# A change to a kernel

A Trainium2 kernel in Tile. Each change is traced through the code before it is run; then its result is given, and at the end why.

## The inputs

From the reference program:

~~~python
D_MODEL = 1024
BATCH = 1
SEQ = 1024
DEPTH = 1
GRID_W = 64
CTX_LEN = 256
D_BRANCH = D_MODEL // 2
NA_HEAD_DIM = 64
NA_HEADS = D_BRANCH // NA_HEAD_DIM
WIN_ROWS = 8
WIN_COLS = 16
Q_COLS = 16
BAND_COLS = min(Q_COLS + WIN_COLS, GRID_W)
SHORT_CONV_W = 3
CONF_CONV_W = 31
N_BRANCH = 3
EPS = 1e-6
NEG_INF = -1e30
A_Q = 0 * D_BRANCH
A_K = 1 * D_BRANCH
A_V = 2 * D_BRANCH
A_Z = 3 * D_BRANCH
B_B = 4 * D_BRANCH
B_C = 5 * D_BRANCH
B_V = 6 * D_BRANCH
B_Z = 7 * D_BRANCH
C_GLU = 8 * D_BRANCH
C_Z = 10 * D_BRANCH
GATES = 11 * D_BRANCH
D_IN = GATES + N_BRANCH * D_MODEL
kernel_name = 'hybrid_na_shortconv_conformer_dit'
_drawn_inputs = setup_inputs
def setup_inputs(seed: int = 0) -> dict:
    key = jax.random.key(seed)
    ks = jax.random.split(key, 20)
    def nrm(k, shape, scale):
        return jax.random.normal(k, shape, jnp.float32) * scale
    return {
        'x': nrm(ks[0], (BATCH, SEQ, D_MODEL), 1.0),
        'c': nrm(ks[1], (BATCH, D_MODEL), 1.0),
        'ctx': nrm(ks[2], (BATCH, CTX_LEN, D_MODEL), 1.0),
        'c_ctx': nrm(ks[3], (D_MODEL,), 1.0),
        'norm_g': 1.0 + nrm(ks[4], (DEPTH, D_MODEL), 0.05),
        'w_ada': nrm(ks[5], (DEPTH, D_MODEL, 3 * D_MODEL), D_MODEL ** -0.5),
        'b_ada': nrm(ks[6], (DEPTH, 3 * D_MODEL), 0.02),
        'w_in': nrm(ks[7], (DEPTH, D_MODEL, D_IN), D_MODEL ** -0.5),
        'q_norm_g': 1.0 + nrm(ks[8], (DEPTH, NA_HEAD_DIM), 0.05),
        'k_norm_g': 1.0 + nrm(ks[9], (DEPTH, NA_HEAD_DIM), 0.05),
        'rpb': nrm(ks[10], (DEPTH, NA_HEADS, 2 * WIN_ROWS - 1, 2 * WIN_COLS - 1), 0.1),
        'conv_short_w': nrm(ks[11], (DEPTH, SHORT_CONV_W, D_BRANCH), SHORT_CONV_W ** -0.5),
        'conv_conf_w': nrm(ks[12], (DEPTH, CONF_CONV_W, D_BRANCH), CONF_CONV_W ** -0.5),
        'conv_conf_b': nrm(ks[13], (DEPTH, D_BRANCH), 0.02),
        'ln_conf_g': 1.0 + nrm(ks[14], (DEPTH, D_BRANCH), 0.05),
        'ln_conf_b': nrm(ks[15], (DEPTH, D_BRANCH), 0.02),
        'w_out_a': nrm(ks[16], (DEPTH, D_BRANCH, D_MODEL), D_BRANCH ** -0.5),
        'w_out_b': nrm(ks[17], (DEPTH, D_BRANCH, D_MODEL), D_BRANCH ** -0.5),
        'w_out_c': nrm(ks[18], (DEPTH, D_BRANCH, D_MODEL), D_BRANCH ** -0.5),
        'w_o': nrm(ks[19], (DEPTH, D_MODEL, D_MODEL), D_MODEL ** -0.5),
    }
def setup_inputs(seed=0):
    import zlib
    import numpy as np
    out = dict(_drawn_inputs(seed))
    spreads = {}
    factors = {'ctx': 3.369,
     'q_norm_g': 8.0,
     'k_norm_g': 8.0,
     'rpb': 49.503,
     'conv_conf_b': 8.0,
     'ln_conf_g': 7.172,
     'ln_conf_b': 27.228}
    for name, (base, spread) in spreads.items():
        noise = np.random.default_rng([zlib.crc32(name.encode()), seed]).standard_normal(out[name].shape)
        drawn = base * np.exp(spread * noise) if base else spread * noise
        out[name] = __import__('jax').numpy.asarray(drawn.astype(out[name].dtype))
    for name, factor in factors.items():
        out[name] = (out[name] * factor).astype(out[name].dtype)
    return out
~~~

## The kernel

This version passes the check below.

~~~python
from contextlib import ExitStack
import concourse.bass as bass
import concourse.tile as tile
from concourse import mybir
from concourse._compat import with_exitstack
from concourse.masks import make_identity
F32 = mybir.dt.float32
F32R = mybir.dt.float32r
BF16 = mybir.dt.bfloat16
AF = mybir.ActivationFunctionType
ALU = mybir.AluOpType
AX = mybir.AxisListType
PSUM = bass.MemoryType.PSUM
DRAM = bass.MemoryType.DRAM
P = 128
D = 1024
KT = 8
S = 1024
L = 256
EPS = 1e-6
HD = 64
IMG_W = 48
TYPE_OFF = (0, 288, 672)
MASK_N = 960
@with_exitstack
def tile_hybrid(ctx: ExitStack, tc, x, xT, cx, cond, crow, ng, w_ada, w_gate, b_ada, wqkv, wz,
                wout, wo, qg, kg, rpbs, mask, cs, cf, cfb, lng, lnb, out, dbg=None):
    nc = tc.nc
    pe, act, dve, pool = nc.tensor, nc.scalar, nc.vector, nc.gpsimd
    cst = ctx.enter_context(tc.tile_pool(name="cst", bufs=1))
    hp_pool = ctx.enter_context(tc.tile_pool(name="hT", bufs=1))
    wp = ctx.enter_context(tc.tile_pool(name="w", bufs=9))
    dram = ctx.enter_context(tc.tile_pool(name="dram", bufs=1, space=DRAM))
    mctx = ExitStack()
    ps_m = mctx.enter_context(tc.tile_pool(name="ps_m", bufs=3, space=PSUM))
    ident = cst.tile([P, P], F32, name="ident")
    make_identity(nc, ident)
    half_neg = cst.tile([P, 8], F32, name="half_neg")
    pool.memset(half_neg, -0.5)
    def const(src, shape, name):
        t = cst.tile(shape, F32, name=name)
        nc.sync.dma_start(t, src)
        return t
    cond_t = const(cond, [P, KT, 2], "cond_t")
    ng_t = const(ng, [P, KT], "ng_t")
    b_t = const(b_ada, [P, 24], "b_t")
    qg_t = const(qg, [P, 1], "qg_t")
    kg_t = const(kg, [P, 1], "kg_t")
    def rsqrt_mean(dst, ss, n, k):
        pool.tensor_scalar(out=dst, in0=ss, scalar1=1.0 / n, scalar2=EPS, op0=ALU.mult, op1=ALU.add)
        pool.tensor_tensor(out=dst, in0=dst, in1=half_neg[:, :k], op=ALU.pow)
    def split_chunk(src, n, lo_eng):
        raw = wp.tile([P, 384], F32, tag="wr", name="wr", bufs=3)
        nc.sync.dma_start(raw[:, :n], src)
        hi = wp.tile([P, 384], F32R, tag="wh", name="wh")
        act.copy(hi[:, :n], raw[:, :n])
        lo = wp.tile([P, 384], F32R, tag="wl", name="wl")
        lo_eng.tensor_tensor(out=lo[:, :n], in0=raw[:, :n], in1=hi[:, :n].bitcast(F32), op=ALU.subtract)
        return hi, lo
    def load_w(src, kts, lo_eng):
        parts = []
        for k0 in range(0, kts, 3):
            n = min(3, kts - k0)
            hi, lo = split_chunk(src[:, k0 * P : (k0 + n) * P], n * P, lo_eng)
            for i in range(n):
                parts.append((hi[:, i * P : (i + 1) * P], lo[:, i * P : (i + 1) * P]))
        return parts
    def mm3(ps, terms):
        n = len(terms)
        for i, (ah, al, bh, bl) in enumerate(terms):
            pe.matmul(ps, ah, bh, start=i == 0, stop=False)
            pe.matmul(ps, ah, bl, start=False, stop=False)
            pe.matmul(ps, al, bh, start=False, stop=i == n - 1)
    def qkv_weights(hp):
        return [split_chunk(wqkv[hp, :, k * 384 : (k + 1) * 384], 384, (dve, pool)[k % 2]) for k in range(KT)]
    vd = [dram.tile([S, P], F32, name=f"vd{i}") for i in range(4)]
    yad = [dram.tile([P, S], F32, name=f"yad{i}") for i in range(4)]
    ud = [dram.tile([P, S], F32, name=f"ud{i}") for i in range(4)]
    zad = [dram.tile([P, S], F32, name=f"zad{i}") for i in range(4)]
    ZA, BG, CG, BV, BZ, CA, CGL, CZ, GT = 0, 4, 8, 12, 16, 20, 24, 28, 32
    B512 = [slice(0, 512), slice(512, 1024)]
    state = {}
    qg8 = cst.tile([P, 1], F32, name="qg8")
    dve.tensor_scalar(out=qg8, in0=qg_t, scalar1=HD ** -0.5, scalar2=None, op0=ALU.mult)
    kgn = cst.tile([P, 1], F32, name="kgn")
    dve.tensor_scalar(out=kgn, in0=kg_t, scalar1=-1.0, scalar2=None, op0=ALU.mult)
    def qkv(hp, w=None):
        w = w or qkv_weights(hp)
        qT = a1.tile([P, S], F32, tag="qT", name="qT")
        kT = a1.tile([P, 8, P], F32, tag="kT", name="kT")
        kcT = a1.tile([P, L], F32, tag="kcT", name="kcT")
        tms = []
        for t in range(8):
            ps = ps_m.tile([P, 512], F32, tag="m", name="ps")
            sl = slice(t * P, (t + 1) * P)
            mm3(ps[:, :384], [(hh[k][:, sl], hl[k][:, sl], w[k][0], w[k][1]) for k in range(KT)])
            tm = a1.tile([P, 256], F32, tag="tm", name="tm", bufs=6)
            norm(ps[:, :256], tm, 4)
            vt = a1.tile([P, P], F32, tag="vt", name="vt", bufs=2)
            act.copy(vt, ps[:, 256:384])
            nc.scalar.dma_start(vd[hp][sl, :], vt)
            tms.append(tm)
            if t % 4 == 3:
                hf = t // 4
                ps = ps_m.tile([P, 512], F32, tag="m", name="psq")
                v = ps.rearrange("p (b r c) -> p r b c", b=4, r=8, c=16)
                for i in range(4):
                    pe.transpose(out=v[:, 2 * i : 2 * i + 2], in_=tms[i][:, :P], identity=ident)
                act.activation(qT[:, hf * 512 : hf * 512 + 512], ps, AF.Identity, scale=qg8)
                ps = ps_m.tile([P, 512], F32, tag="m", name="psk")
                v = ps.rearrange("p (j r c) -> p r j c", j=8, r=8, c=8)
                for i in range(4):
                    pe.transpose(out=v[:, 2 * i : 2 * i + 2], in_=tms[i][:, P:], identity=ident)
                act.activation(kT[:, :, hf * HD : hf * HD + HD], ps.rearrange("p (j n) -> p j n", j=8), AF.Identity, scale=kgn)
                tms = []
        vb = a1.tile([P, 8, P], F32, tag="vb", name="vb")
        vsrc = vd[hp].rearrange("(r j c) d -> j r c d", r=16, j=8, c=8)
        for j in range(8):
            nc.sync.dma_start(vb[:, j, :], vsrc[j])
        vc = [a1.tile([P, 2, P], F32R, tag=f"vc{h}", name="vc") for h in range(2)]
        psc = [ps_m.tile([P, 512], F32, tag="m", name="psc") for t in range(2)]
        for k in range(KT):
            if k % 2 == 0:
                cht = a1.tile([P, 2, 2 * L], F32R, tag="cht", name="cht", bufs=2)
                nc.sync.dma_start(cht.bitcast(F32), chd[k : k + 2].rearrange("k p n -> p k n"))
            wh, wl = w[k][0][:, 128:384], w[k][1][:, 128:384]
            for t in range(2):
                o = psc[t][:, :256]
                a, b = cht[:, k % 2, t * P : t * P + P], cht[:, k % 2, L + t * P : L + t * P + P]
                pe.matmul(o, a, wh, start=k == 0, stop=False)
                pe.matmul(o, a, wl, start=False, stop=False)
                pe.matmul(o, b, wh, start=False, stop=k == KT - 1)
        pst_ = ps_m.tile([P, 512], F32, tag="m", name="pskc")
        for t in range(2):
            tm = a1.tile([P, 256], F32, tag="tm", name="tmc", bufs=6)
            norm(psc[t][:, :P], tm[:, :P], 2)
            pe.transpose(out=pst_[:, t * P : (t + 1) * P], in_=tm[:, :P], identity=ident)
            act.copy(tm[:, P:], psc[t][:, P:256])
            for h in range(2):
                hs = slice(h * HD, h * HD + HD)
                hi, lo = vc[h][:, t, hs], vc[h][:, t, HD - h * HD : P - h * HD]
                src = tm[:, P + h * HD : P + h * HD + HD]
                act.copy(hi, src)
                pool.tensor_tensor(out=lo, in0=src, in1=hi.bitcast(F32), op=ALU.subtract)
        act.activation(kcT, pst_[:, :L], AF.Identity, scale=kgn)
        state[hp] = (qT, kT, kcT, vb, vc)
    def norm(ps, dst, n):
        sq = a1.tile([P, 256], F32, tag="sqh", name="sqh", bufs=1)
        act.activation(sq[:, : n * HD], ps, AF.Square)
        ss = a1.tile([P, 4], F32, tag="ssh", name="ssh", bufs=3)
        dve.tensor_reduce(out=ss[:, :n], in_=sq[:, : n * HD].rearrange("p (h d) -> p h d", d=HD), axis=AX.X, op=ALU.add)
        rsqrt_mean(ss[:, :n], ss[:, :n], HD, n)
        dve.tensor_tensor(out=dst.rearrange("p (h d) -> p h d", d=HD), in0=ps.rearrange("p (h d) -> p h d", d=HD),
                          in1=ss[:, :n].rearrange("p (h o) -> p h o", o=1).broadcast_to([P, n, HD]), op=ALU.mult)
    hh = [hp_pool.tile([P, S], F32R, name=f"hh{k}") for k in range(KT)]
    hl = [hp_pool.tile([P, S], F32R, name=f"hl{k}") for k in range(KT)]
    rp = ctx.enter_context(tc.tile_pool(name="rp", bufs=6, side="right"))
    chd = dram.tile([KT, P, 2 * L], F32, name="chd")
    def tmp(name="tmp"):
        return rp.tile([P, 512], F32, tag="tmp", name=name)
    a1ctx = ExitStack()
    a1 = a1ctx.enter_context(tc.tile_pool(name="a1", bufs=1))
    A_t = cst.tile([P, KT, 2], F32, name="A_t")
    B_t = cst.tile([P, KT, 2], F32, name="B_t")
    with tc.tile_pool(name="st", bufs=1) as st, tc.tile_pool(name="ps_t", bufs=1, space=PSUM) as pst:
        sig = st.tile([P, KT, 2], F32, name="sig")
        sc_t = st.tile([P, KT, 2], F32, name="sc_t")
        s4 = st.tile([P, KT, 4], F32, name="s4")
        s4r = st.tile([P, KT, 4], F32R, name="s4r")
        act.activation(sig, cond_t, AF.Sigmoid)
        pool.memset(s4, 0.0)
        dve.tensor_tensor(out=sc_t, in0=cond_t, in1=sig, op=ALU.mult)
        dve.tensor_copy(s4[:, :, 0::2], sc_t)
        dve.tensor_copy(s4r[:, :, 0::2], sc_t)
        dve.tensor_tensor(out=s4r[:, :, 1::2], in0=sc_t, in1=s4r[:, :, 0::2].bitcast(F32), op=ALU.subtract)
        def ada(col0):
            pr = [pst.tile([4, 512], F32, tag=f"ada{b}", name=f"ada{b}") for b in range(2)]
            for k in range(KT):
                w = st.tile([P, D], F32, tag="wada", name="wada", bufs=6)
                nc.sync.dma_start(w, w_ada[k, :, col0 : col0 + D])
                if k % 8 == 7:
                    for b in range(2):
                        pe.matmul(pr[b], s4[:, k, :], w[:, b * 512 : (b + 1) * 512], start=False, stop=True)
                else:
                    for b in range(2):
                        sl = slice(b * 512, (b + 1) * 512)
                        wh = st.tile([P, 512], F32R, tag="wadah", name="wadah", bufs=2)
                        act.copy(wh, w[:, sl])
                        wl = st.tile([P, 512], F32R, tag="wadal", name="wadal", bufs=2)
                        dve.tensor_tensor(out=wl, in0=w[:, sl], in1=wh.bitcast(F32), op=ALU.subtract)
                        pe.matmul(pr[b], s4r[:, k, :], wh, start=k == 0, stop=False)
                        pe.matmul(pr[b], s4r[:, k, :], wl, start=False, stop=False)
            row = [tmp("row")[:4] for b in range(2)]
            act.copy(row[0], pr[0])
            dve.tensor_copy(row[1], pr[1])
            pt = pst.tile([P, KT, 4], F32, tag="adat", name="adat")
            for k in range(KT):
                pe.transpose(out=pt[:, k, :], in_=row[k // 4][:, k % 4 * P : k % 4 * P + P], identity=ident[:4, :4])
            return pt
        def bcast2(t):
            return t.rearrange("p (k o) -> p k o", o=1).broadcast_to([P, KT, 2])
        def load_rows(src, t):
            xt = st.tile([P, D], F32, tag="xt", name="xt", bufs=5)
            nc.sync.dma_start(xt, src[t * P : (t + 1) * P, :])
            return xt
        def normed(xt):
            sq = st.tile([P, D], BF16, tag="sq", name="sq")
            ss = st.tile([P, 1], F32, tag="ss", name="ss", bufs=2)
            act.activation(sq, xt, AF.Square, accum_out=ss)
            rs = st.tile([P, 1], F32, tag="rs", name="rs", bufs=2)
            rsqrt_mean(rs, ss, D, 1)
            dve.tensor_scalar(out=xt, in0=xt, scalar1=rs, scalar2=None, op0=ALU.mult)
            return xt
        def modulated(tiles, i, his, los, t0):
            n = len(tiles) * P
            xs = []
            for k in range(KT):
                pt = pst.tile([P, 512], F32, tag="xT", name="xT_ps", bufs=2)
                for j, xt in enumerate(tiles):
                    pe.transpose(out=pt[:, j * P : (j + 1) * P], in_=xt[:, k * P : (k + 1) * P], identity=ident)
                xh = st.tile([P, 512], F32, tag="xh", name="xh", bufs=9)
                if k % 2:
                    act.activation(xh[:, :n], pt[:, :n], AF.Identity, scale=A_t[:, k, i : i + 1])
                else:
                    dve.tensor_scalar(out=xh[:, :n], in0=pt[:, :n], scalar1=A_t[:, k, i : i + 1], scalar2=None, op0=ALU.mult)
                xs.append(xh)
            step = P if t0 == 0 and i == 0 else n
            for a, b in ((0, step), (step, n)):
                if a == b:
                    continue
                for k in range(KT):
                    sl = slice(t0 * P + a, t0 * P + b)
                    if his is None:
                        cht = st.tile([P, 2 * L], F32R, tag="chs", name="chs", bufs=3)
                        hi, lo = cht[:, :L], cht[:, L:]
                    else:
                        hi, lo = his[k][:, sl], los[k][:, sl]
                    act.activation(hi, xs[k][:, a:b], AF.Identity, bias=B_t[:, k, i : i + 1])
                    dve.scalar_tensor_tensor(out=lo, in0=xs[k][:, a:b], scalar=B_t[:, k, i : i + 1],
                                             in1=hi.bitcast(F32), op0=ALU.add, op1=ALU.subtract)
                    if his is None:
                        nc.sync.dma_start(chd[k], cht.bitcast(F32))
        x0 = [load_rows(x, t) for t in range(4)]
        for xt in x0:
            normed(xt)
        pa = ada(D)
        t1 = st.tile([P, KT, 2], F32, name="t1")
        dve.tensor_tensor(out=t1, in0=pa[:, :, 0::2], in1=bcast2(b_t[:, 8:16]), op=ALU.add)
        dve.tensor_tensor(out=t1, in0=pa[:, :, 1::2], in1=t1, op=ALU.add)
        dve.scalar_tensor_tensor(out=A_t, in0=t1, scalar=1.0, in1=bcast2(ng_t), op0=ALU.add, op1=ALU.mult)
        pb = ada(0)
        dve.tensor_tensor(out=B_t, in0=pb[:, :, 0::2], in1=bcast2(b_t[:, 0:8]), op=ALU.add)
        dve.tensor_tensor(out=B_t, in0=pb[:, :, 1::2], in1=B_t, op=ALU.add)
        modulated(x0, 0, hh, hl, 0)
        w0 = qkv_weights(0)
        x1 = [normed(load_rows(x, t)) for t in range(4, 8)]
        modulated(x1, 0, hh, hl, 4)
        xc = [normed(load_rows(cx, t)) for t in range(2)]
        modulated(xc, 1, None, None, 0)
        qkv(0, w0)
    with tc.tile_pool(name="at", bufs=1, reuse_waits="tile") as at, \
            tc.tile_pool(name="ps_s", bufs=1, space=PSUM) as ps_s, \
            tc.tile_pool(name="ps_p", bufs=2, space=PSUM) as ps_p:
        mk = []
        for hf in range(2):
            m = at.tile([P, MASK_N], BF16, name=f"mk{hf}")
            for i in range(3):
                o, n = TYPE_OFF[i], (288, 384, 288)[i]
                mt_ = at.tile([P, 384], F32, tag="bias", name="mt_", bufs=3)
                nc.sync.dma_start(mt_[:, :n], mask[hf, :, o : o + n])
                act.copy(m[:, o : o + n], mt_[:, :n])
            mk.append(m)
        pbuf = []
        for i in range(4):
            t = at.tile([P, 768], F32, name=f"pbuf{i}")
            pad = t[:, :512].rearrange("p (j m) -> p j m", j=4)
            pool.memset(pad[:, :, 96:] if i % 2 == 0 else pad[:, :, :32], 0.0)
            pbuf.append(t)
        def stacks(hp, h):
            qT, kT, kcT, vb, vc = state[hp]
            hs = slice(h * HD, h * HD + HD)
            os = slice(HD - h * HD, P - h * HD)
            qd = at.tile([P, S], F32R, tag=f"qd{h}", name="qd")
            ql = at.tile([P, S], F32R, tag=f"ql{h}", name="ql")
            ks = at.tile([P, 8, P], F32R, tag=f"ks{h}", name="ks")
            kc = at.tile([P, L], F32R, tag=f"kc{h}", name="kc")
            vs = at.tile([P, 8, P], F32R, tag=f"vs{h}", name="vs")
            dve.tensor_copy(qd[hs], qT[hs])
            dve.tensor_copy(qd[os], qT[hs])
            dve.tensor_tensor(out=ql[hs], in0=qT[hs], in1=qd[hs].bitcast(F32), op=ALU.subtract)
            act.copy(kc[hs], kcT[hs])
            dve.tensor_tensor(out=kc[os], in0=kcT[hs], in1=kc[hs].bitcast(F32), op=ALU.subtract)
            act.copy(ks[hs], kT[hs])
            dve.tensor_tensor(out=ks[os], in0=kT[hs], in1=ks[hs].bitcast(F32), op=ALU.subtract)
            act.copy(vs[:, :, hs], vb[:, :, hs])
            pool.tensor_tensor(out=vs[:, :, os], in0=vb[:, :, hs], in1=vs[:, :, hs].bitcast(F32), op=ALU.subtract)
            return qd, ql, ks, kc, vs, vc[h]
        def attend(hp):
            ya = at.tile([P, 16, 64], F32, tag="ya", name="ya", bufs=1)
            for h in range(2):
                head = 2 * hp + h
                qd, ql, ks, kc, vs, vc = stacks(hp, h)
                hs = slice(h * HD, h * HD + HD)
                os = slice(HD - h * HD, P - h * HD)
                vt = []
                for hf in range(2):
                    v = at.tile([P, 12, IMG_W], F32, tag="vimg", name="vimg", bufs=3)
                    nc.sync.dma_start(v, rpbs[head, :, 4 - 4 * hf : 16 - 4 * hf])
                    vt.append(v)
                for cb in range(4):
                    j0, j1 = max(0, 2 * cb - 1), min(8, 2 * cb + 3)
                    n = j1 - j0
                    ty = (0, 1, 1, 2)[cb]
                    jj = j0 - (2 * cb - 1)
                    pts = []
                    for hf in range(2):
                        bias = at.tile([P, 384], F32, tag="bias", name="bias", bufs=3)
                        bv = bias[:, : n * 96].rearrange("p (j r c) -> p j r c", j=n, r=12)
                        iv = vt[hf][:, :, jj * 8 : (jj + n) * 8].rearrange("p r (j c) -> p j r c", j=n)
                        mv = mk[hf][:, TYPE_OFF[ty] : TYPE_OFF[ty] + n * 96].rearrange("p (j r c) -> p j r c", j=n, r=12)
                        pool.tensor_tensor(out=bv, in0=mv, in1=iv, op=ALU.subtract)
                        sl = ps_s.tile([P, 512], F32, tag="sl", name="sl")
                        sc = ps_s.tile([P, 512], F32, tag="sc", name="sc")
                        qs = slice(hf * 512 + cb * P, hf * 512 + cb * P + P)
                        rs = slice(hf * 32, hf * 32 + 96)
                        slv = sl[:, : n * 96].rearrange("p (j m) -> p j m", j=n)
                        pe.matmul(sc[:, :L], qd[:, qs], kc, start=True, stop=False)
                        pe.matmul(sc[:, :L], ql[hs, qs], kc[hs], start=False, stop=True)
                        pe.matmul(slv, qd[:, qs], ks[:, j0:j1, rs], start=True, stop=False)
                        pe.matmul(slv, ql[hs, qs], ks[hs, j0:j1, rs], start=False, stop=True)
                        mn = at.tile([P, 4], F32, tag="mn", name="mn", bufs=4)
                        dve.tensor_reduce(out=mn[:, 0:1], in_=sc[:, :L], axis=AX.X, op=ALU.min)
                        pt = pbuf[(cb % 2) * 2 + hf]
                        pl = pt[:, :512].rearrange("p (j m) -> p j m", j=4)[:, :n, rs]
                        dve.tensor_tensor_reduce(pl, slv, bias[:, : n * 96].rearrange("p (j m) -> p j m", j=n),
                                                 1.0, mn[:, 0:1], ALU.add, ALU.min, mn[:, 1:2])
                        act.activation(pt[:, 512:768], sc[:, :L], AF.Exp, bias=mn[:, 1:2], scale=-1.0, accum_out=mn[:, 2:3])
                        act.activation(pl, pl, AF.Exp, bias=mn[:, 1:2], scale=-1.0, accum_out=mn[:, 3:4])
                        dve.tensor_tensor(out=mn[:, 0:1], in0=mn[:, 2:3], in1=mn[:, 3:4], op=ALU.add)
                        dve.reciprocal(out=mn[:, 0:1], in_=mn[:, 0:1])
                        dve.tensor_scalar(out=pl, in0=pl, scalar1=mn[:, 0:1], scalar2=None, op0=ALU.mult)
                        dve.tensor_scalar(out=pt[:, 512:768], in0=pt[:, 512:768], scalar1=mn[:, 0:1], scalar2=None, op0=ALU.mult)
                        pts.append(pt)
                    chunks = [(c * P, vs[:, j0 + c, :]) for c in range(n)] + [(512 + t * P, vc[:, t, :]) for t in range(2)]
                    py = ps_s.tile([P, 512], F32, tag="py", name="py")
                    for g in range(0, n + 2, 2):
                        m = min(2, n + 2 - g)
                        pp = ps_p.tile([P, 512], F32, tag="pp", name="pp")
                        for c in range(m):
                            o = chunks[g + c][0]
                            for hf in range(2):
                                pe.transpose(out=pp[:, c * 256 + hf * P : c * 256 + hf * P + P],
                                             in_=pts[hf][:, o : o + P], identity=ident)
                        ph = at.tile([P, 512], F32R, tag="ph", name="ph", bufs=3)
                        act.copy(ph[:, : m * 256], pp[:, : m * 256])
                        plo = at.tile([P, 512], F32R, tag="plo", name="plo", bufs=3)
                        dve.tensor_tensor(out=plo[:, : m * 256], in0=pp[:, : m * 256], in1=ph[:, : m * 256].bitcast(F32), op=ALU.subtract)
                        for c in range(m):
                            a = chunks[g + c][1]
                            cs_ = slice(c * 256, c * 256 + 256)
                            pe.matmul(py[:, :256], a, ph[:, cs_], start=g + c == 0, stop=False)
                            pe.matmul(py[:, :256], a, plo[:, cs_], start=False, stop=g + c == n + 1)
                    yl = at.tile([P, 256], F32, tag="yl", name="yl", bufs=2)
                    act.copy(yl[hs], py[os, :256])
                    dve.tensor_tensor(out=ya[hs, :, cb * 16 : cb * 16 + 16],
                                      in0=py[hs, :256].rearrange("p (r c) -> p r c", c=16),
                                      in1=yl[hs].rearrange("p (r c) -> p r c", c=16), op=ALU.add)
            nc.sync.dma_start(yad[hp], ya.rearrange("p r c -> p (r c)"))
        def glu(i):
            sg = []
            w = load_w(wz[CGL + i], KT, pool)
            for b in range(2):
                ps = ps_m.tile([P, 512], F32, tag="m", name="gps")
                mm3(ps, [(w[k][0], w[k][1], hh[k][:, B512[b]], hl[k][:, B512[b]]) for k in range(KT)])
                t = tmp("flt")
                act.activation(t, ps, AF.Sigmoid)
                sg.append(t)
            w = load_w(wz[CA + i], KT, pool)
            for b in range(2):
                ps = ps_m.tile([P, 512], F32, tag="m", name="aps")
                mm3(ps, [(w[k][0], w[k][1], hh[k][:, B512[b]], hl[k][:, B512[b]]) for k in range(KT)])
                dve.tensor_tensor(out=sg[b], in0=ps, in1=sg[b], op=ALU.mult)
                nc.sync.dma_start(ud[i][:, B512[b]], sg[b])
        def za(i):
            w = load_w(wz[ZA + i], KT, pool)
            for b in range(2):
                ps = ps_m.tile([P, 512], F32, tag="m", name="zaps")
                mm3(ps, [(w[k][0], w[k][1], hh[k][:, B512[b]], hl[k][:, B512[b]]) for k in range(KT)])
                t = tmp("flt")
                act.activation(t, ps, AF.Sigmoid)
                dve.tensor_tensor(out=t, in0=ps, in1=t, op=ALU.mult)
                nc.sync.dma_start(zad[i][:, B512[b]], t)
        for hp in range(4):
            attend(hp)
            if hp < 3:
                qkv(hp + 1)
            glu(hp)
        for i in range(4):
            za(i)
        ahead = {}
        for dm in range(2):
            w = load_w(wz[GT + dm], KT, pool)
            ahead[0, dm] = []
            for b in range(2):
                ps = ps_m.tile([P, 512], F32, tag="m", name="gps")
                mm3(ps, [(w[k][0], w[k][1], hh[k][:, B512[b]], hl[k][:, B512[b]]) for k in range(KT)])
                t = tmp("gsig")
                act.activation(t, ps, AF.Sigmoid)
                ahead[0, dm].append(t)
    mctx.close()
    a1ctx.close()
    bp = ctx.enter_context(tc.tile_pool(name="bp", bufs=1, reuse_waits="tile"))
    ps_x = ctx.enter_context(tc.tile_pool(name="ps_x", bufs=8, space=PSUM, reuse_waits="tile"))
    cnt = [0]
    def zproj(ct):
        w = load_w(wz[ct], KT, pool if ct % 2 else dve)
        banks = []
        for b in range(2):
            ps = ps_x.tile([P, 512], F32, tag="x", name="zps")
            sl = slice(b * 512, b * 512 + 512)
            mm3(ps, [(w[k][0], w[k][1], hh[k][:, sl], hl[k][:, sl]) for k in range(KT)])
            banks.append(ps)
        return banks
    def silu(ps):
        t = tmp("sg")
        act.activation(t, ps, AF.Sigmoid)
        dve.tensor_tensor(out=t, in0=ps, in1=t, op=ALU.mult)
        return t
    def split(hi, lo, src, eng):
        act.copy(hi, src)
        eng.tensor_tensor(out=lo, in0=src, in1=hi.bitcast(F32), op=ALU.subtract)
    def big(name, n=S, dt=F32):
        return bp.tile([P, n], dt, tag="big", name=name, bufs=25)
    def ytile(name):
        return big(name, dt=F32R)
    cf_t = const(cf, [P, 4, 31], "cf_t")
    cfb_t = const(cfb, [P, 4], "cfb_t")
    lng_t = const(lng, [P, 4], "lng_t")
    lnb_t = const(lnb, [P, 4], "lnb_t")
    cs_t = const(cs, [P, 4, 3], "cs_t")
    ones = cst.tile([P, P], F32, name="ones")
    pool.memset(ones, 1.0)
    onesr = cst.tile([P, P], F32R, name="onesr")
    act.copy(onesr, ones)
    cv = []
    def conv_steps():
        for i in range(4):
            u = big("upad", 1056)
            pool.memset(u[:, 0:15], 0.0)
            pool.memset(u[:, 1039:1056], 0.0)
            nc.sync.dma_start(u[:, 15:1039], ud[i])
            y = big(f"cv{i}")
            cv.append(y)
            dve.tensor_scalar(out=y, in0=u[:, 0:S], scalar1=cf_t[:, i, 0:1], scalar2=cfb_t[:, i : i + 1], op0=ALU.mult, op1=ALU.add)
            yield
            for j in range(1, 31):
                dve.scalar_tensor_tensor(out=y, in0=u[:, j : j + S], scalar=cf_t[:, i, j : j + 1], in1=y, op0=ALU.mult, op1=ALU.add)
                yield
    conv = conv_steps()
    def conv_step(n):
        for _ in range(n):
            next(conv, None)
    gate = cst.tile([P, KT], F32, name="gate")
    cr = big("cr")
    nc.sync.dma_start(cr, crow.broadcast_to([P, D]))
    crs = big("crs")
    act.activation(crs, cr, AF.Sigmoid)
    pool.tensor_tensor(out=crs, in0=crs, in1=cr, op=ALU.mult)
    for k in range(KT):
        gw = big("gw")
        nc.sync.dma_start(gw, w_gate[k])
        dve.tensor_tensor_reduce(gw, gw, crs, 1.0, 0.0, ALU.mult, ALU.add, gate[:, k : k + 1])
    dve.tensor_tensor(out=gate, in0=gate, in1=b_t[:, 16:24], op=ALU.add)
    mt = [None] * KT
    mfin = []
    def merge(br, ys):
        for dm in range(KT):
            gs = ahead.get((br, dm))
            if gs is None:
                g = zproj(GT + br * KT + dm)
            w = load_w(wout[br, dm], 4, dve if dm % 2 else pool)
            if br == 0:
                mt[dm] = big("mt")
                conv_step(8)
            if gs is None:
                gs = []
                for b in range(2):
                    t = tmp("gsig")
                    act.activation(t, g[b], AF.Sigmoid)
                    gs.append(t)
            for b in range(2):
                sl = B512[b]
                ps = ps_x.tile([P, 512], F32, tag="x", name="ops")
                mm3(ps, [(w[k][0], w[k][1], ys[k][0][:, sl], ys[k][1][:, sl]) for k in range(4)])
                if br == 0:
                    dve.tensor_tensor(out=mt[dm][:, sl], in0=ps, in1=gs[b], op=ALU.mult)
                else:
                    dve.tensor_tensor(out=gs[b], in0=ps, in1=gs[b], op=ALU.mult)
                    (pool if br == 1 else dve).tensor_tensor(out=mt[dm][:, sl], in0=mt[dm][:, sl], in1=gs[b], op=ALU.add)
            if br == 2:
                mh = big("mh", dt=F32R)
                ml = big("ml", dt=F32R)
                for b in range(2):
                    split(mh[:, B512[b]], ml[:, B512[b]], mt[dm][:, B512[b]], dve)
                mfin.append((mh, ml))
    yb_s = []
    for i in range(4):
        u = big("bu", 1026)
        pool.memset(u[:, 0:1], 0.0)
        pool.memset(u[:, 1025:1026], 0.0)
        conv_step(4)
        c = zproj(CG + i)
        cc = []
        for b in range(2):
            t = tmp("cg")
            act.copy(t, c[b])
            cc.append(t)
        conv_step(4)
        v = zproj(BV + i)
        for b in range(2):
            dve.tensor_tensor(out=u[:, 1 + b * 512 : 513 + b * 512], in0=v[b], in1=cc[b], op=ALU.mult)
        y = big("by")
        dve.tensor_scalar(out=y, in0=u[:, 0:S], scalar1=cs_t[:, i, 0:1], scalar2=None, op0=ALU.mult)
        for j in (1, 2):
            dve.scalar_tensor_tensor(out=y, in0=u[:, j : j + S], scalar=cs_t[:, i, j : j + 1], in1=y, op0=ALU.mult, op1=ALU.add)
        conv_step(4)
        g = zproj(BG + i)
        for b in range(2):
            dve.tensor_tensor(out=y[:, B512[b]], in0=g[b], in1=y[:, B512[b]], op=ALU.mult)
        conv_step(4)
        z = zproj(BZ + i)
        yh, yl_ = ytile("ybh"), ytile("ybl")
        for b in range(2):
            t = silu(z[b])
            pool.tensor_tensor(out=t, in0=t, in1=y[:, B512[b]], op=ALU.mult)
            split(yh[:, B512[b]], yl_[:, B512[b]], t, dve)
        yb_s.append((yh, yl_))
    ya_s = []
    for i in range(4):
        ya, za_ = big("yain"), big("zain")
        nc.sync.dma_start(ya, yad[i])
        nc.sync.dma_start(za_, zad[i])
        yh, yl_ = ytile("yah"), ytile("yal")
        for b in range(2):
            pool.tensor_tensor(out=ya[:, B512[b]], in0=za_[:, B512[b]], in1=ya[:, B512[b]], op=ALU.mult)
            split(yh[:, B512[b]], yl_[:, B512[b]], ya[:, B512[b]], dve)
        ya_s.append((yh, yl_))
    merge(0, ya_s)
    conv_step(200)
    def col_sums(src_fn):
        res = []
        for b in range(2):
            ps = ps_x.tile([P, 512], F32, tag="x", name="sums")
            for i in range(4):
                s = src_fn(i, b)
                hi = bp.tile([P, 512], F32R, tag="lnh", name="lnh", bufs=2)
                lo = bp.tile([P, 512], F32R, tag="lnl", name="lnl", bufs=2)
                split(hi, lo, s, dve)
                pe.matmul(ps, onesr, hi, start=i == 0, stop=False)
                pe.matmul(ps, onesr, lo, start=False, stop=i == 3)
            res.append(ps)
        return res
    sums = col_sums(lambda i, b: cv[i][:, B512[b]])
    for b in range(2):
        for i in range(4):
            dve.scalar_tensor_tensor(out=cv[i][:, B512[b]], in0=sums[b], scalar=-1.0 / 512, in1=cv[i][:, B512[b]], op0=ALU.mult, op1=ALU.add)
    def square(i, b):
        t = tmp("sq")
        act.activation(t, cv[i][:, B512[b]], AF.Square)
        return t
    sums = col_sums(square)
    var = cst.tile([P, KT], F32, name="var")
    for b in range(2):
        for t in range(4):
            j = tmp("junk")
            dve.tensor_tensor_reduce(j[:, :P], sums[b][:, t * P : (t + 1) * P], ident, 1.0, 0.0, ALU.mult, ALU.add,
                                     var[:, b * 4 + t : b * 4 + t + 1])
    rsqrt_mean(var, var, 512, KT)
    for b in range(2):
        ps = ps_x.tile([P, 512], F32, tag="x", name="rstd")
        for t in range(4):
            j = tmp("diag")
            dve.tensor_scalar(out=j[:, :P], in0=ident, scalar1=var[:, b * 4 + t : b * 4 + t + 1], scalar2=None, op0=ALU.mult)
            pe.matmul(ps[:, t * P : (t + 1) * P], ones, j[:, :P], start=True, stop=True)
        for i in range(4):
            c = cv[i][:, B512[b]]
            dve.tensor_tensor(out=c, in0=ps, in1=c, op=ALU.mult)
            dve.tensor_scalar(out=c, in0=c, scalar1=lng_t[:, i : i + 1], scalar2=lnb_t[:, i : i + 1], op0=ALU.mult, op1=ALU.add)
            t = tmp("lsg")
            act.activation(t, c, AF.Sigmoid)
            pool.tensor_tensor(out=c, in0=c, in1=t, op=ALU.mult)
    merge(1, yb_s)
    ys = []
    for i in range(4):
        z = zproj(CZ + i)
        yh, yl_ = ytile("ych"), ytile("ycl")
        for b in range(2):
            t = silu(z[b])
            pool.tensor_tensor(out=t, in0=t, in1=cv[i][:, B512[b]], op=ALU.mult)
            split(yh[:, B512[b]], yl_[:, B512[b]], t, dve)
        ys.append((yh, yl_))
    merge(2, ys)
    for dm in range(KT):
        w = load_w(wo[dm], KT, pool if dm % 2 else dve)
        xr = big("xr")
        nc.sync.dma_start(xr, xT[dm])
        for b in range(2):
            ps = ps_x.tile([P, 512], F32, tag="x", name="fin")
            sl = B512[b]
            mm3(ps, [(w[k][0], w[k][1], mfin[k][0][:, sl], mfin[k][1][:, sl]) for k in range(KT)])
            o = tmp("o")
            dve.scalar_tensor_tensor(out=o, in0=ps, scalar=gate[:, dm : dm + 1], in1=xr[:, sl], op0=ALU.mult, op1=ALU.add)
            nc.sync.dma_start(out[dm, :, sl], o)
def _mask():
    import numpy as np
    m = np.zeros((2, P, MASK_N), np.float32)
    for hf in range(2):
        for ty, cb in enumerate((0, 1, 3)):
            j0, j1 = max(0, 2 * cb - 1), min(8, 2 * cb + 3)
            r = np.arange(8)[:, None] + 8 * hf
            kr = np.arange(12)[None, :] + 4 * hf
            rs = np.clip(r - 4, 0, 8)
            okr = (kr >= rs) & (kr < rs + 8)
            c = np.arange(16)[:, None] + 16 * cb
            kc = np.arange(j0 * 8, j1 * 8)[None, :]
            st = np.clip(c - 8, 0, 48)
            okc = ((kc >= st) & (kc < st + 16)).reshape(16, j1 - j0, 8)
            ok = okr[:, None, None, :, None] & okc[None, :, :, None, :]
            n = (j1 - j0) * 96
            m[hf, :, TYPE_OFF[ty] : TYPE_OFF[ty] + n] = np.where(ok, 0.0, 1e30).reshape(P, n)
    return m
def arrays(i):
    import numpy as np
    a = {n: np.asarray(v) for n, v in i.items()}
    c = np.ascontiguousarray
    w_in, w_ada = a["w_in"][0], a["w_ada"][0]
    x = a["x"][0]
    rp = np.pad(a["rpb"][0], ((0, 0), (4, 5), (8, 9)))
    sh, sr, sc = rp.strides
    rp = np.lib.stride_tricks.as_strided(rp[:, 7:, 15:], (8, 8, 16, 16, IMG_W), (sh, -sr, -sc, sr, sc))
    return {
        "x": c(x),
        "xT": c(x.T).reshape(KT, P, S),
        "cx": c(a["ctx"][0]),
        "cond": c(np.stack([a["c"][0], a["c_ctx"]], -1).reshape(KT, P, 2).transpose(1, 0, 2)),
        "crow": c(a["c"].reshape(1, D)),
        "ng": c(a["norm_g"][0].reshape(KT, P).T),
        "w_ada": c(w_ada[:, : 2 * D]).reshape(KT, P, 2 * D),
        "w_gate": c(w_ada[:, 2 * D :].T).reshape(KT, P, D),
        "b_ada": c(a["b_ada"][0].reshape(24, P).T),
        "wqkv": c(w_in[:, :1536].reshape(KT, P, 3, 4, P).transpose(3, 1, 0, 2, 4)).reshape(4, P, KT * 384),
        "wz": c(w_in[:, 1536:].reshape(KT, P, 56, P).transpose(2, 1, 0, 3)).reshape(56, P, D),
        "wout": c(np.stack([a[n][0] for n in ("w_out_a", "w_out_b", "w_out_c")])
                  .reshape(3, 4, P, KT, P).transpose(0, 3, 2, 1, 4)).reshape(3, KT, P, 512),
        "wo": c(a["w_o"][0].reshape(KT, P, KT, P).transpose(2, 1, 0, 3)).reshape(KT, P, D),
        "qg": c(np.tile(a["q_norm_g"][0], 2).reshape(P, 1)),
        "kg": c(np.tile(a["k_norm_g"][0], 2).reshape(P, 1)),
        "rpbs": c(rp).reshape(8, P, 16, IMG_W),
        "mask": _mask(),
        "cs": c(a["conv_short_w"][0].reshape(3, 4, P).transpose(2, 1, 0)),
        "cf": c(a["conv_conf_w"][0].reshape(31, 4, P).transpose(2, 1, 0)),
        "cfb": c(a["conv_conf_b"][0].reshape(4, P).T),
        "lng": c(a["ln_conf_g"][0].reshape(4, P).T),
        "lnb": c(a["ln_conf_b"][0].reshape(4, P).T),
    }
def build(ins):
    import concourse.bacc as bacc
    nc = bacc.Bacc("TRN2", target_bir_lowering=False, num_devices=1, dynamic_dma_scratch_size=1024)
    aps = {n: nc.dram_tensor(f"in_{n}", v.shape, F32, kind="ExternalInput").ap() for n, v in ins.items()}
    out = nc.dram_tensor("out_0", (KT, P, S), F32, kind="ExternalOutput").ap()
    with tile.TileContext(nc, schedule_with_timeline_sim=True) as tc:
        tile_hybrid(tc, **aps, out=out)
    return nc
def kernel(**inputs):
    from concourse.bass_utils import run_bass_kernel_spmd
    import numpy as np
    ins = arrays(inputs)
    nc = build(ins)
    r = run_bass_kernel_spmd(nc, [{f"in_{n}": v for n, v in ins.items()}], core_ids=[0])
    return np.ascontiguousarray(r.results[0]["out_0"].reshape(D, S).T).reshape(1, S, D)
~~~

## The check

Each version is built for the chip and then run in the instruction-level simulator with its race detector on. The run must end, and the outputs must be finite and agree with the reference within bounds. A version can fail by a data race, a semaphore race, a deadlock, NaN or inf, wrong values, a read of memory that it has not written, or a refusal by the build. The simulator fills memory that was never written with NaN and refuses most reads of bytes that still belong to an earlier tile. Tile gives a tile its slot at its first write; tiles of one tag take their slots in the order in which the code first writes them, while other ready work may be reordered; a deadlock over slots is found when the kernel is built.

## Change 1, to the kernel above

~~~diff
--- before.py
+++ after.py
@@ -32,7 +32,8 @@
     wp = ctx.enter_context(tc.tile_pool(name="w", bufs=9))
     dram = ctx.enter_context(tc.tile_pool(name="dram", bufs=1, space=DRAM))
     mctx = ExitStack()
-    ps_m = mctx.enter_context(tc.tile_pool(name="ps_m", bufs=3, space=PSUM))
+    ps_m = mctx.enter_context(tc.tile_pool(name="ps_m", bufs=2, space=PSUM))
+    ps_q = mctx.enter_context(tc.tile_pool(name="ps_q", bufs=1, space=PSUM))
     ident = cst.tile([P, P], F32, name="ident")
     make_identity(nc, ident)
     half_neg = cst.tile([P, 8], F32, name="half_neg")
@@ -94,20 +95,20 @@
             ps = ps_m.tile([P, 512], F32, tag="m", name="ps")
             sl = slice(t * P, (t + 1) * P)
             mm3(ps[:, :384], [(hh[k][:, sl], hl[k][:, sl], w[k][0], w[k][1]) for k in range(KT)])
-            tm = a1.tile([P, 256], F32, tag="tm", name="tm", bufs=6)
-            norm(ps[:, :256], tm, 4)
-            vt = a1.tile([P, P], F32, tag="vt", name="vt", bufs=2)
-            act.copy(vt, ps[:, 256:384])
-            nc.scalar.dma_start(vd[hp][sl, :], vt)
+            tm = a1.tile([P, 256], F32, tag="tm", name="tm", bufs=5)
+            raw = a1.tile([P, 384], F32, tag="raw", name="raw", bufs=3)
+            act.copy(raw, ps[:, :384])
+            norm(raw[:, :256], tm, 4)
+            nc.scalar.dma_start(vd[hp][sl, :], raw[:, 256:])
             tms.append(tm)
             if t % 4 == 3:
                 hf = t // 4
-                ps = ps_m.tile([P, 512], F32, tag="m", name="psq")
+                ps = ps_q.tile([P, 512], F32, tag="q", name="psq")
                 v = ps.rearrange("p (b r c) -> p r b c", b=4, r=8, c=16)
                 for i in range(4):
                     pe.transpose(out=v[:, 2 * i : 2 * i + 2], in_=tms[i][:, :P], identity=ident)
                 act.activation(qT[:, hf * 512 : hf * 512 + 512], ps, AF.Identity, scale=qg8)
-                ps = ps_m.tile([P, 512], F32, tag="m", name="psk")
+                ps = ps_q.tile([P, 512], F32, tag="q", name="psk")
                 v = ps.rearrange("p (j r c) -> p r j c", j=8, r=8, c=8)
                 for i in range(4):
                     pe.transpose(out=v[:, 2 * i : 2 * i + 2], in_=tms[i][:, P:], identity=ident)
@@ -130,16 +131,17 @@
                 pe.matmul(o, a, wh, start=k == 0, stop=False)
                 pe.matmul(o, a, wl, start=False, stop=False)
                 pe.matmul(o, b, wh, start=False, stop=k == KT - 1)
-        pst_ = ps_m.tile([P, 512], F32, tag="m", name="pskc")
+        pst_ = ps_q.tile([P, 512], F32, tag="q", name="pskc")
         for t in range(2):
-            tm = a1.tile([P, 256], F32, tag="tm", name="tmc", bufs=6)
-            norm(psc[t][:, :P], tm[:, :P], 2)
+            tm = a1.tile([P, 256], F32, tag="tm", name="tmc", bufs=5)
+            raw = a1.tile([P, 384], F32, tag="raw", name="rawc", bufs=3)
+            act.copy(raw[:, :256], psc[t][:, :256])
+            norm(raw[:, :P], tm[:, :P], 2)
             pe.transpose(out=pst_[:, t * P : (t + 1) * P], in_=tm[:, :P], identity=ident)
-            act.copy(tm[:, P:], psc[t][:, P:256])
             for h in range(2):
                 hs = slice(h * HD, h * HD + HD)
                 hi, lo = vc[h][:, t, hs], vc[h][:, t, HD - h * HD : P - h * HD]
-                src = tm[:, P + h * HD : P + h * HD + HD]
+                src = raw[:, P + h * HD : P + h * HD + HD]
                 act.copy(hi, src)
                 pool.tensor_tensor(out=lo, in0=src, in1=hi.bitcast(F32), op=ALU.subtract)
         act.activation(kcT, pst_[:, :L], AF.Identity, scale=kgn)
@@ -304,7 +306,7 @@
                 os = slice(HD - h * HD, P - h * HD)
                 vt = []
                 for hf in range(2):
-                    v = at.tile([P, 12, IMG_W], F32, tag="vimg", name="vimg", bufs=3)
+                    v = at.tile([P, 12, IMG_W], F32, tag="vimg", name="vimg", bufs=2)
                     nc.sync.dma_start(v, rpbs[head, :, 4 - 4 * hf : 16 - 4 * hf])
                     vt.append(v)
                 for cb in range(4):
@@ -410,7 +412,8 @@
     mctx.close()
     a1ctx.close()
     bp = ctx.enter_context(tc.tile_pool(name="bp", bufs=1, reuse_waits="tile"))
-    ps_x = ctx.enter_context(tc.tile_pool(name="ps_x", bufs=8, space=PSUM, reuse_waits="tile"))
+    ps_x = ctx.enter_context(tc.tile_pool(name="ps_x", bufs=6, space=PSUM, reuse_waits="tile"))
+    ps_l = ctx.enter_context(tc.tile_pool(name="ps_l", bufs=2, space=PSUM, reuse_waits="tile"))
     cnt = [0]
     def zproj(ct):
         w = load_w(wz[ct], KT, pool if ct % 2 else dve)
@@ -430,7 +433,7 @@
         act.copy(hi, src)
         eng.tensor_tensor(out=lo, in0=src, in1=hi.bitcast(F32), op=ALU.subtract)
     def big(name, n=S, dt=F32):
-        return bp.tile([P, n], dt, tag="big", name=name, bufs=25)
+        return bp.tile([P, n], dt, tag="big", name=name, bufs=24)
     def ytile(name):
         return big(name, dt=F32R)
     cf_t = const(cf, [P, 4, 31], "cf_t")
@@ -547,10 +550,12 @@
         ya_s.append((yh, yl_))
     merge(0, ya_s)
     conv_step(200)
+    def ltmp(name):
+        return bp.tile([P, 512], F32, tag="ltmp", name=name, bufs=2)
     def col_sums(src_fn):
         res = []
         for b in range(2):
-            ps = ps_x.tile([P, 512], F32, tag="x", name="sums")
+            ps = ps_l.tile([P, 512], F32, tag="l", name="sums")
             for i in range(4):
                 s = src_fn(i, b)
                 hi = bp.tile([P, 512], F32R, tag="lnh", name="lnh", bufs=2)
@@ -565,28 +570,28 @@
         for i in range(4):
             dve.scalar_tensor_tensor(out=cv[i][:, B512[b]], in0=sums[b], scalar=-1.0 / 512, in1=cv[i][:, B512[b]], op0=ALU.mult, op1=ALU.add)
     def square(i, b):
-        t = tmp("sq")
+        t = ltmp("sq")
         act.activation(t, cv[i][:, B512[b]], AF.Square)
         return t
     sums = col_sums(square)
     var = cst.tile([P, KT], F32, name="var")
     for b in range(2):
         for t in range(4):
-            j = tmp("junk")
+            j = ltmp("junk")
             dve.tensor_tensor_reduce(j[:, :P], sums[b][:, t * P : (t + 1) * P], ident, 1.0, 0.0, ALU.mult, ALU.add,
                                      var[:, b * 4 + t : b * 4 + t + 1])
     rsqrt_mean(var, var, 512, KT)
     for b in range(2):
-        ps = ps_x.tile([P, 512], F32, tag="x", name="rstd")
+        ps = ps_l.tile([P, 512], F32, tag="l", name="rstd")
         for t in range(4):
-            j = tmp("diag")
+            j = ltmp("diag")
             dve.tensor_scalar(out=j[:, :P], in0=ident, scalar1=var[:, b * 4 + t : b * 4 + t + 1], scalar2=None, op0=ALU.mult)
             pe.matmul(ps[:, t * P : (t + 1) * P], ones, j[:, :P], start=True, stop=True)
         for i in range(4):
             c = cv[i][:, B512[b]]
             dve.tensor_tensor(out=c, in0=ps, in1=c, op=ALU.mult)
             dve.tensor_scalar(out=c, in0=c, scalar1=lng_t[:, i : i + 1], scalar2=lnb_t[:, i : i + 1], op0=ALU.mult, op1=ALU.add)
-            t = tmp("lsg")
+            t = ltmp("lsg")
             act.activation(t, c, AF.Sigmoid)
             pool.tensor_tensor(out=c, in0=c, in1=t, op=ALU.mult)
     merge(1, yb_s)
~~~

### Trace

1. Hunks in order.
- `ps_m` 3→2 banks; new PSUM pool `ps_q` (tag "q", 1 bank).
- `qkv` main loop: "tm" 6→5; "vt" removed; new "raw" [128,384], 3 slots; `norm` and the `vd` DMA read `raw`; `psq`, `psk` move to "q".
- `qkv` context part: `pskc` to "q"; `rawc` copied from `psc[t]`; `src` reads `raw`.
- "vimg" 3→2.
- `ps_x` 8→6; new `ps_l` with 2 banks.
- "big" 25→24.
- New tag "ltmp" [128,512], 2 slots in `bp`; `sums`, `rstd` move to "l"; `sq`, `junk`, `diag`, `lsg` move to "ltmp".

2. PSUM banks. Setup: m 2 + q 1 + ada0, ada1, adat 3 + xT 2 = 8. Attention: 2 + 1 + sl, sc, py 3 + pp 2 = 8. After `mctx.close()`: 6 + 2 = 8. Every phase fits eight banks.

3. SBUF in `a1`. "tm" loses 1024 B, "vt" loses 1024 B, "raw" adds 3×1536 = 4608 B: net +2560 B. Setup phase in bytes: `hT` 16×4096 = 65536; `w` 21×1536 = 32256; `rp` 12288; `cst` about 2200; `a1`: qT 4096, kT 4096, kcT 1024, tm 5120, raw 4608, vb 4096, vc 2048, cht 8192, sqh 1024, ssh about 100 = 34404; `st`: wada 24576, wadah and wadal 8192, xt 20480, sq 2048, xh 18432, chs 6144, small about 700 = 80572. Sum about 227,250. The limit is a little under 229,376 less the 1024 B scratch, about 228,200. About 1 KiB remains, subject to padding of small tiles.

4. Attention phase. `at`: mk 3840, bias 4608, pbuf 12288, qd/ql 16384, ks 8192, kc 2048, vs 8192, ya 4096, vimg 2×2304 = 4608, ph/plo 12288, yl 2048, mn about 128 = 78,720. This is below the 80,572 of `st`, so it fits. Last phase: "big" loses 4224 B and "ltmp" adds 4096 B, a net decrease of 128 B.

5. Tags "m", "raw", "tm", "q" in `qkv`. Each `ps` has one reader, `act.copy(raw, ps[:, :384])`, so two slots alternate. `raw` is written over all 384 columns before `norm` reads 0:256 and the DMA reads 256:384; the DMA source is SBUF. "tm": t=0..3 hold four slots until the transposes at t=3; t=4 takes the fifth; t=5 waits on transposes written earlier in the code. `psk` waits for the activation reading `psq`, which needs nothing later. `psc[0]`, `psc[1]` take both "m" slots and are freed by `act.copy(raw[:, :256], ...)`; `pst_` is in "q". `src` reads columns 128:256 of `rawc`, inside the copied range. In `norm`, `in0` and `in1` are now both SBUF, both from partition 0. These hunks close.

6. "vimg" with 2 slots. One head holds `vt[0]`, `vt[1]`; their last readers are the bias subtractions at cb=3, which precede the next head's loads and need nothing from them. `glu`, `za` and `ahead` free each "m" tile with one or two readers whose "tmp" tile is available.

7. "x" with 6 and "l" with 2. `merge` holds `g[0]`, `g[1]` until the sigmoids, then two `ops` tiles: at most 4. The first `sums` pair is read by the mean subtraction; the second pair is first written after `square`, which needs that subtraction. `rstd` b=0 needs a slot freed by the `junk` reductions, all before `rsqrt_mean(var, ...)`. The `sq`, `diag` and `lsg` tiles in "ltmp" have readers directly after the write, and nothing reads `junk`. No cycle.

8. Does "big" fit 24? Write order first. The generator's first `upad`/`cv0` come at `conv_step(4)` in i=0, after `cr`, `crs`, eight `gw` and `bu0`. Each channel takes 31 steps: step 1 creates u0, cv0; step 32 u1, cv1; step 63 u2, cv2; step 94 u3, cv3. The B loop runs 64 steps, so cv0..cv2 and u2 exist at its end. u2 is read through step 93.

9. End of B loop: live are yb 8, cv0..2, u2 = 12. A loop, i=3: six earlier yah/yal, plus yain, zain, yah, yal = 12+6+4 = 22. After it: 8+8+3+1 = 20.

10. `merge(0)`. `mt[dm] = big("mt")` precedes `conv_step(8)`, but the first write of `mt[dm]` follows it. dm=0 runs steps 65–72, mt0 → 21. dm=1: 73–80, 22. dm=2: 81–88, 23. dm=3: 89–96; u2's last read is step 93 → 22; u3 → 23; cv3 → 24; then mt3 needs a 25th in code order.

11. This agrees with the old 25 only so far; continuing: u3 is read through step 124, which falls in dm=7 (121–128). With u3 live, mt3..mt6 would make 25, 26, 27, 28, which exceeds the passing 25. Resolution: the code order in which a tag's slots are taken does not hold non-first writes of tiles already allotted behind a later tile's waiting first write. The conv steps 95–124 read u3 and update cv3, both already allotted, and need no new slot. They can be scheduled ahead of a waiting `mt` write, freeing u3. So u3 is releasable, and the binding count excludes it.

12. Which tiles cannot be freed before `mt7` is written? yb 8 are read by `merge(1)`; cv 4 are read until the C loop; ya 8 are read by the matmuls of every dm, the last being dm=7; mt0..mt7 are 8. That would be 28 for mt7, again above 25. Recheck: ya tiles are freed by matmuls, not by `mt` writes. The `ops` matmuls of later dm can run ahead into PSUM while the `mt` write waits. With N slots, N−20 `mt` tiles fit: 5 at 25 (mt0..4), 4 at 24 (mt0..3).

13. At 25: dm=5,6,7 must run ahead. Each has 2 `ops` tiles held until `mt` exists. `ys[0]` is fully read only when dm=7, b=1's first term issues, so six `ops` tiles are live, plus `g` for dm=7 passing through: 8 banks suffice. "tmp": `gs` of dm=5,6,7 would hold six slots of 6, and the `ops` matmuls do not need `gs`. This explains the passing version.

14. At 24 with "x" = 6: mt4 waits, so dm=4,5,6,7 must run ahead. Freeing `ys[0]` needs `ops` of dm=4 (2), 5 (2), 6 (2), 7 (2) = 8 live "x" tiles, each read only by `dve.tensor_tensor(out=mt[dm]...)`. Tag order puts `zps` of dm=7 after the six `ops` of dm=4..6, which already fill all 6 slots. Even earlier, `gs` of dm=4..6 fill "tmp". `ps_l` banks are not open to tag "x".

15. Can another "big" tile be freed? yb's readers in `merge(1)` need "x" tiles later in tag order. cv's last readers need `zproj(CZ+i)`, also "x". All `gw`, `bu`, `by`, `upad`, `yain`, `zain` are already counted as free. The cycle: mt4 waits for a "big" slot; the slot waits for dm=7's matmuls; these wait for an "x" slot; that waits for the mt4 write.

16. Weighing. The slot cycle of steps 14–15 holds on every schedule and should be found at build. The setup SBUF total is within about 1 KiB of the limit, a possible space refusal but not shown by the sum. The `raw`, "q", "vimg", "l" and "ltmp" changes close. The forecast is a deadlock in `merge(0)`.

Verdict before the run: it deadlocks (chance of passing: 6 in 100).

### Result

The version deadlocked.

~~~text
DeadlockException: Deadlock detected!
Tile mt_7999 (needed by I-8025, InstTensorTensor from kernel.py::499) is waiting for a slot of tag 'big' of pool 'bp' (bufs=24); all of that tag's slots are held by cv0_6250, cv1_6803, cv2_7441, cv3_7883, mt_7586, mt_7635, mt_7752, mt_7873, yah_7530, yah_7542, yah_7554, yah_7566, yal_7531, yal_7543, yal_7555, yal_7567, ybh_6551, ybh_6873, ybh_7190, ybh_7512, ybl_6552, ybl_6874, ybl_7191, ybl_7513.
Tile zps_8300 (needed by I-8301, InstMatmult from kernel.py::72) is waiting for a slot of tag 'x' of pool 'ps_x' (bufs=6); all of that tag's slots are held by ops_8012, ops_8026, ops_8133, ops_8147, ops_8254, ops_8268.
Tile wh_8684 (needed by I-8685, InstTensorCopy from kernel.py::57) is waiting for a slot of tag 'wh' (without tag= or offset=, a tile's tag is its name) of pool 'w' (bufs=9); all of that tag's slots are held by wh_8284, wh_8290, wh_8296, wh_8352, wh_8358, wh_8610, wh_8616, wh_8622, wh_8678.
Tile wr_8734 (needed by I-8735, InstDMACopy from kernel.py::55) is waiting for a slot of tag 'wr' (without tag= or offset=, a tile's tag is its name) of pool 'w' (bufs=3); all of that tag's slots are held by wr_8682, wr_8722, wr_8728.
If the tiles on a line above must be live at the same time, raise bufs= for their tag or give some of them another tag.
  line 683, in kernel: nc = build(ins)
  line 676, in build: with tile.TileContext(nc, schedule_with_timeline_sim=True) as tc:
~~~

## Trying a fix

Steps 14 and 15 found this cycle: mt_7999 is `mt[4]`, zps_8300 belongs to dm=7, and six `ops` hold "x". The 24 in `big` set it off. A 25th slot would break it; its 4224 bytes fit beside "ltmp" if "lnh" and "lnl" give up 4096.

~~~diff
--- before.py
+++ after.py
@@ -434,5 +434,5 @@
         eng.tensor_tensor(out=lo, in0=src, in1=hi.bitcast(F32), op=ALU.subtract)
     def big(name, n=S, dt=F32):
-        return bp.tile([P, n], dt, tag="big", name=name, bufs=24)
+        return bp.tile([P, n], dt, tag="big", name=name, bufs=25)
     def ytile(name):
         return big(name, dt=F32R)
@@ -559,6 +559,6 @@
             for i in range(4):
                 s = src_fn(i, b)
-                hi = bp.tile([P, 512], F32R, tag="lnh", name="lnh", bufs=2)
-                lo = bp.tile([P, 512], F32R, tag="lnl", name="lnl", bufs=2)
+                hi = bp.tile([P, 512], F32R, tag="lnh", name="lnh", bufs=1)
+                lo = bp.tile([P, 512], F32R, tag="lnl", name="lnl", bufs=1)
                 split(hi, lo, s, dve)
                 pe.matmul(ps, onesr, hi, start=i == 0, stop=False)
~~~

With 25, `mt[4]` is written. dm=5, 6 and 7 run ahead with exactly six `ops` in "x" and six `gs` in "tmp", and dm=7's matmuls free the `yah`/`yal` tiles. Single "lnh" and "lnl" slots wait only for matmuls and the subtractions in `split` already able to run. The last phase totals about 226,624 bytes, as in the passing kernel. The risks are zero slack in two tags and the setup phase, near 227,700 of about 228,200 bytes. Chance of passing: 84 in 100.

The patched version passed the check.

The run confirms that 25 "big" slots with six "x" banks build, and that the space suffices; the patched version was not run on a chip. It cures the fault for the check. It gives up the cut from 25 to 24, and with one slot each for "lnh" and "lnl" the next split in `col_sums` waits for the matmul reading the last. No run tested those two lines alone. The `bufs=6` of `ps_x` stays, without slack.

## Why change 1 failed

The rule comes from the check: a slot is taken at the first write, in code order within a tag, and a wait that closes on itself is found at build. What protected these lines before the change was the fifth `mt` tile: with 25 slots only dm=5 to 7 had to run ahead, and their six `ops` tiles fitted in eight banks.

On a chip. The build stops while the instructions are being ordered, so no program exists and nothing reaches a chip.

The trace in hindsight. Steps 12, 14 and 15 decided it, and the message lists the holders they name. Step 7 is false for "x": it allows `merge` at most 4 tiles and finds no cycle, while six `ops` tiles held all the slots. Step 14 overrode it.

Step 11's overcount was corrected within that step. No upad appears among the holders, which agrees with that correction.

Step 13's account of the original passing was inferred from the code. The patched version passed with 25 and six "x" banks, which agrees with it. Step 14's remark that `gs` fills "tmp" is not reported in the message.

The SBUF sum of step 3 was approximate and left padding open; its "about 2200" for `cst` is short of the 2560 bytes that the tiles of that pool take before padding. The patched version keeps the "raw", "q", "vimg", "l" and "ltmp" changes and passed, which settles that doubt, steps 5 and 6, and the "l" and "ltmp" parts of step 7 for the check.

To carry over. When `bufs` of a shared tag is lowered, count, for each new tile, that tile and the earlier ones whose last access, read or write, does not come before its first write. If the count exceeds the slots, check whether the readers that must run ahead to free one can get slots in every other tag that they and their inputs need. Here those are the PSUM banks of "x", the slots of "tmp" and the weight slots "wr", "wh" and "wl".
